# A change to a kernel

A Trainium2 kernel in raw Bass. Each change is traced through the code before it is run; then its result is given, and at the end why.

## The inputs

From the reference program:

~~~python
D_MODEL = 1024
BATCH = 1
SEQ = 256
DEPTH = 2
CHUNK = 64
N_A_LAYERS = DEPTH // 2
N_B_LAYERS = DEPTH - N_A_LAYERS
SSM_EXPAND = 2
D_INNER = SSM_EXPAND * D_MODEL
SSM_HEAD_DIM = 64
SSM_HEADS = D_INNER // SSM_HEAD_DIM
SSM_GROUPS = 8
SSM_HEADS_PER_GROUP = SSM_HEADS // SSM_GROUPS
D_STATE = 128
D_CONV = 4
CONV_DIM = D_INNER + 2 * SSM_GROUPS * D_STATE
D_IN_PROJ = 2 * D_INNER + 2 * SSM_GROUPS * D_STATE + SSM_HEADS
DT_MIN = 1e-3
DT_MAX = 1e-1
SB_HEADS = 16
SB_HEAD_DIM = D_MODEL // SB_HEADS
SB_WIDTH = SB_HEADS * SB_HEAD_DIM
Q_BLOCK = 128
D_FF = 4 * D_MODEL
DEEPNORM_ALPHA = (2 * DEPTH) ** 0.25
DEEPNORM_BETA = (8 * DEPTH) ** -0.25
LN_EPS = 1e-5
RMS_EPS = 1e-5
DEPTH_2 = 1
H_A = 8
HD_A = 64
W_A = H_A * HD_A
MOBA_BLOCK = 256
MOBA_TOPK = 3
Q_CHUNK = 64
NUM_BUCKETS = 32
MAX_EXACT = NUM_BUCKETS // 2
MAX_DISTANCE = 128
H_B = 4
HD_B = 128
W_B = H_B * HD_B
CONV_K = 4
DN_CHUNK = 64
N_GROUPS = 4
EXPERTS_PER_GROUP = 8
TOPK_IN_GROUP = 2
D_FF_EXPERT = 256
def setup_inputs(seed=0):
    out = dict(first_inputs(seed))
    for name, value in second_inputs(seed + 1).items():
        if name != "x":
            out[name + "_2"] = value
    return out
def setup_inputs(seed=0):
    import zlib
    import numpy as np
    out = dict(_drawn_inputs(seed))
    spreads = {}
    factors = {'ssm_conv_b': 3.473,
     'rel_bias_2': 3.225,
     'final_norm_w_2': 7.716,
     'norm1_w_2': 8.0,
     'norm2_w_2': 5.204,
     'b_mod_2': 3.135,
     'onorm_w_2': 8.0,
     'b_rg_2': 8.0,
     'b_re_2': 45.626}
    for name, (base, spread) in spreads.items():
        noise = np.random.default_rng([zlib.crc32(name.encode()), seed]).standard_normal(out[name].shape)
        drawn = base * np.exp(spread * noise) if base else spread * noise
        out[name] = jnp.asarray(drawn.astype(out[name].dtype))
    for name, factor in factors.items():
        out[name] = (out[name] * factor).astype(out[name].dtype)
    return out
~~~

## The kernel

This version passes the check below. Parts that the changes do not touch are left out, as marked.

~~~python
from contextlib import ExitStack
import concourse.bass as bass
from concourse import mybir
F32 = mybir.dt.float32
F32R = mybir.dt.float32r
ACT = mybir.ActivationFunctionType
ALU = mybir.AluOpType
AX_X = mybir.AxisListType.X
P = 128
T = 256
TT = T // P
D = 1024
# ... lines 13 to 16 left out
EPS2 = 1e-6
# ... lines 18 to 39 left out
CONST = {}
_n = 0
for _name, _count in [("ident", 128), ("anti", 128), ("triu_ones", 256), ("mask_neg", 256), ("later", 128),
# ... lines 43 to 82 left out
PLACE = {u: p for p, u in enumerate(ORDER)}
# ... lines 84 to 97 left out
    return at(f"mlp{m}", max(2 * e - 1, 0))
def mlp_down_at(m, e):
    return at(f"mlp{m}", 2 * e + 2 if e < CHUNKS - 1 else 31)
def kq_at(i):
    return at(("k", "q")[i % 2], i // 2)
O_BANKS = ((5, 1), (0, 3))
DENSE = (4, 3)
LAST_BANKS = ((5, 6), (0, 1))
OUT_BANKS = ((1, 7), (2, 3))
X_BANKS = (4, 0, 2, 3)
DT_AFTER = 9
def unit_half(t, c):
    return t[:, :].rearrange("p (k f) -> p k f", k=KD)[:, :, c * P:(c + 1) * P]
def wait(eng, sem, value):
    if isinstance(value, int) and value <= 0:
        return
    eng.wait_ge(sem, value)
class Steps:
    def __init__(self, eng, sem):
        self.eng, self.sem, self.n = eng, sem, 0
# ... lines 118 to 121 left out
def build(nc, x, weights, small, consts, levels, onehot, cols, rows, ln_rows, rms_rows, b_mod, rel_bias, out):
    with ExitStack() as ctx:
# ... lines 124 to 128 left out
        PS = ctx.enter_context(nc.psum_tensor("banks", [P, 8, 512], F32))
# ... lines 130 to 142 left out
        ident = const[:, slice(*CONST["ident"])]
        anti = const[:, slice(*CONST["anti"])]
        triu_ones = const[:, slice(*CONST["triu_ones"])]
        triu, ones = triu_ones[:, 0:128], triu_ones[:, 128:256]
        mask_neg = const[:, slice(*CONST["mask_neg"])]
        later = const[:, slice(*CONST["later"])]
        before = const[:, slice(*CONST["before"])]
# ... lines 150 to 155 left out
        mhalf = tiny[:, 34:42]
# ... lines 157 to 217 left out
        mx, nmx, sums, l2r = (tiny2[:, 16 * n:16 * n + 16] for n in range(4))
# ... lines 219 to 221 left out
        gdec = tiny[:, 88:96]
        ncum = tiny[:, 96:104]
        necum = tiny[:, 104:112]
        ecum = tiny[:, 112:120]
        rn = mem("l2_rstd", 96, [P, 8, T])
# ... lines 227 to 269 left out
        S = Signals()
# ... lines 271 to 277 left out
        def _(sp):
# ... lines 279 to 281 left out
            for u, (name, n) in enumerate(ORDER):
# ... lines 283 to 288 left out
                if u == 3:
                    sp.dma_start(small_raw[:, :], small).then_inc(S["const_in"], 16)
                    sp.dma_start(row[:, :], rows.to_broadcast([P, ROWS_W])).then_inc(S["const_in"], 16)
# ... lines 292 to 299 left out
        def _(act):
# ... lines 301 to 317 left out
            def softplus(n, ready, before=0):
                act.wait_ge(S[ready[0]], ready[1])
                step(A(st[:, 0:n], sx[:, 0:n], ACT.Abs))
                A(st[:, 0:n], st[:, 0:n], ACT.Exp, scale=-1.0).then_inc(S[ready[2]], 1)
                act.wait_ge(S[ready[2]], before + 1)
                A(sw[:, 0:n], st[:, 0:n], ACT.Ln, bias=1.0).then_inc(S[ready[2]], 1)
# ... lines 324 to 333 left out
            for n in range(16):
                act.wait_ge(S["unit_done"], at("in", n) + 1)
                for c in range(2):
                    ct = 2 * n + c
                    A(acc[n % 2][:, c, :], PS[:, n % 4, c * T:(c + 1) * T], ACT.Identity,
                      bias=cc["conv_b"][:, ct:ct + 1], scale=cc["conv_w"][:, 4 * ct + 3:4 * ct + 4]
# ... lines 340 to 346 left out
                if n == DT_AFTER + 2:
                    act.preload_act_table_set("natural_log_exp_and_others")
                    step(A(rr["a_log"], rr["a_log"], ACT.Exp))
# ... lines 350 to 355 left out
            act.wait_ge(S["small_mm"], 1 + 1)
# ... lines 357 to 366 left out
            def decay(hp):
# ... lines 368 to 373 left out
                A(dec[hp % 3][:, :, :], dec[hp % 3][:, :, :], ACT.Exp).then_inc(S["exp_done"], 1)
# ... lines 375 to 453 left out
            def kq_read(i, bank):
                act.wait_ge(S["unit_done"], kq_at(i) + 1)
                dst, scale = ((kT, 1.0), (qT, 0.125))[i % 2]
                A(dst[:, i // 2 * 2:i // 2 * 2 + 2, :], PS[:, bank, :].rearrange("p (c t) -> p c t", c=2),
                  ACT.Copy, scale=scale).then_inc(S["kq_read"], 1)
# ... lines 459 to 464 left out
            def soft(p):
# ... lines 466 to 471 left out
                step(A(a, a, ACT.Exp, scale=-1.0))
                A(a, a, ACT.Ln, bias=1.0).then_inc(S["att_read"], 1)
            def weights_of(p):
                act.wait_ge(S["att_normed"], p + 1)
                A(wbuf[p % 2][:, :, :], wbuf[p % 2][:, :, :], ACT.Exp).then_inc(S["att_weight"], 1)
            act.preload_act_table_set("natural_log_exp_and_others")
# ... lines 478 to 525 left out
            act.wait_ge(S["small_read"], 2 + 1)
            A(beta.rearrange("p (t n) -> p t n", t=TT), bg[:, :, 0:4], ACT.Sigmoid).then_inc(S["small_act"], 1)
            act.preload_act_table_set("natural_log_exp_and_others")
            step(A(rr["a_log2"], rr["a_log2"], ACT.Exp))
            softplus(8, ("small_read", 4, "dt_exp"), 2)
            for n in range(4):
# ... lines 532 to 534 left out
                if n < 2:
                    A(qaT[:, 2 * n:2 * n + 2, :], x, ACT.Copy, scale=0.125).then_inc(S["qk_read"], 1)
# ... lines 537 to 539 left out
            def conv2_first(n):
                act.wait_ge(S["unit_done"], at("conv2", n) + 1)
                for c in range(2):
                    w = cc["conv2_w"][:, 4 * (2 * n + c) + 3:4 * (2 * n + c) + 4]
                    A(qkvT[:, 2 * n + c, :], PS[:, 6 + n % 2, c * T:(c + 1) * T], ACT.Copy, scale=w
                      ).then_inc(S["conv_first"], 1)
                split(at("conv2", n) + AHEAD)
            def conv2_silu(n):
                act.wait_ge(S["conv_done"], 16 + n + 1)
                A(qkvT[:, 2 * n:2 * n + 2, :], qkvT[:, 2 * n:2 * n + 2, :], ACT.Silu).then_inc(S["silu_done"], 1)
                if n < 4:
                    act.wait_ge(S["silu_done"], 16 + n + 1)
                    act.wait_ge(S["h_saved"], 16)
                    A(rn[:, 2 * n:2 * n + 2, :], qkvT[:, 2 * n:2 * n + 2, :], ACT.Square).then_inc(S["l2_sq"], 1)
            def gate_sigmoid(c):
                act.wait_ge(S["unit_done"], at("gate", 2 * c + 1) + 1)
                for t in range(TT):
                    A((gate_a, gate_b)[c // 2][:, t, 512 * (c % 2):512 * (c % 2) + 512], PS[:, 6 + t, :], ACT.Sigmoid
                      ).then_inc(S["gate_read"], 1)
# ... lines 559 to 565 left out
            def s_exp(n):
                act.wait_ge(S["att_top"], SB_PAIRS + n + 1)
                wait(act, S["att_second"], SB_PAIRS + n - 1)
                for c, (b, e) in enumerate(((0, P), (P, 384))):
                    A(prob[n % 2][:, b:e], zbuf[n % 2][:, b:e][:, ::-1], ACT.Exp, bias=nmx[:, 2 * n + c:2 * n + c + 1],
# ... lines 571 to 577 left out
                if n % 2 == 1 and n >= 3:
                    ya_high((n - 3) // 2)
                if n in CONV_IN_HEAD:
                    conv2_first(CONV_IN_HEAD[n])
                for i in SILU_IN_HEAD.get(n, ()):
                    conv2_silu(i)
# ... lines 584 to 589 stand in the diff
                act.wait_ge(S["dec_arg"], t + 1)
                d = LT[:, 4 * t:4 * t + 4, :]
                A(d, d, ACT.Exp).then_inc(S["dec_exp"], 1)
            gate_sigmoid(0)
            for t in range(TT):
                act.wait_ge(S["n_tr"], t + 1)
# ... lines 596 to 636 left out
            for t in range(TT):
                A(route[:, 1, t, 0:4], lg[:, t, 0:4], ACT.Exp, bias=rsc[:, 2 + t:3 + t], accum_out=rsc[:, 4 + t:5 + t]
                  ).then_inc(S["small_act"], 1)
            act.wait_ge(S["rt_max"], 2)
            A(rsc[:, 10:12], rsc[:, 10:12], ACT.Exp).then_inc(S["small_act"], 1)
# ... lines 642 to 685 left out
            act.wait_ge(S["small_read"], 6 + 1)
# ... lines 687 to 698 left out
        def _(pe):
# ... lines 700 to 740 left out
            def to_T_tile(r, t, source, ready, banks):
                for half in range(2):
                    pe.wait_ge(S["h_half"], ready + 2 * t + half + 1)
                    for c in range(4):
                        d = (4 * half + c) * P
                        last = pe.transpose(tr_bank(0, banks + t + 2 * half)[:, c, :], source[:, t, d:d + P], ident)
                    last.then_inc(S["tr_done"], 1)
            def to_T(r, source, ready, banks=4):
                for n in range(4):
# ... lines 750 to 752 left out
                    for c in range(4):
                        last = pe.transpose(tr_bank(n, banks + n)[:, c, :], source[:, t, (k + c) * P:(k + c + 1) * P],
                                            ident)
# ... lines 756 to 771 left out
            def small_columns(b, rows, n):
                for t in range(TT):
                    last = pe.transpose(PS[:, b, T + 64 * t:T + 64 * t + n], rows[:, t * P:(t + 1) * P],
                                        ident[0:n, 0:n])
# ... lines 776 to 784 left out
            for n in range(16):
# ... lines 786 to 790 left out
                if n == DT_AFTER + 1:
                    pe.wait_ge(S["narrow_sb"], 1)
                    small_columns(4, dt_rows, 32).then_inc(S["small_mm"], 1)
            da = da_all.rearrange("p (t n) -> p t n", t=TT)
            pe.wait_ge(S["da_done"], 1)
            mm(PS[:, 5, 0:32], triu, da[:, 0, :], start=True, stop=True)
            mm(PS[:, 5, 32:64], ones, da[:, 0, :], start=True, stop=False)
            mm(PS[:, 5, 32:64], triu, da[:, 1, :], start=False, stop=True)
            mm(PS[0:32, 6, 0:T], da[:, 0, :], triu_ones, start=True, stop=False)
            mm(PS[0:32, 6, P:T], da[:, 1, :], triu, start=False, stop=True).then_inc(S["small_mm"], 1)
            def x_rows(n):
                pe.wait_ge(*(S["conv_done"], 13 + n) if n < 4 else (S["x_read"], n - 3))
                t, k = n // 4, 4 * (n % 4)
                for c in range(4):
                    last = pe.transpose(tr_bank(n, X_BANKS[n % 4])[:, c, :], xbcT[:, k + c, t * P:(t + 1) * P], ident)
# ... lines 806 to 817 left out
            pe.wait_ge(S["small_read"], 2)
# ... lines 819 to 824 left out
            def running(hp):
                wait(pe, S["d_read"], hp - 1)
                for c in range(2):
                    o, one = PS[:, 2 + hp % 2, c * T:(c + 1) * T], pick[:, 2 * hp + c:2 * hp + c + 1].to_broadcast([32, P])
# ... lines 829 to 839 left out
            def group_sums(g):
                pe.wait_ge(S["sq_done"], g + 1)
                wait(pe, S["yn_done"], 2 * g)
                for t in range(TT):
                    for c in range(2):
                        last = mm(PS[:, 6, t:t + 1], ysq[:, c, t * P:(t + 1) * P], ones[:, 0:1],
                                  start=c == 0, stop=c == 1)
                last.then_inc(S["ms_done"], 1)
            def group_scale(g):
                pe.wait_ge(S["y_rstd"], g + 1)
                for t in range(TT):
                    last = mm(PS[:, 6, T + t * P:T + (t + 1) * P],
                              yrs[:, 2 * g + t:2 * g + t + 1].to_broadcast([P, P]), ident, start=True, stop=True)
# ... lines 853 to 896 left out
            def mod_sum(i, bank, parts=range(4)):
                for c in parts:
                    mm(PS[:, bank + c, :], ones, mod[:, 2 * i + c // 2, 512 * (c % 2):512 * (c % 2) + 512], start=True,
                       stop=True).then_inc(S["mod_sum"], 1)
            def mlp(m, r, between):
# ... lines 902 to 909 left out
                def rows_to_T(t):
                    pe.wait_ge(S["sq2_done"], CHUNKS * m + t + 1)
                    for c in range(4):
                        last = pe.transpose(tr_bank(0, 2 + t)[:, c, :], sbuf[t][:, c * P:(c + 1) * P], ident)
# ... lines 914 to 966 left out
            def sb_scores(p):
# ... lines 968 to 974 left out
                for c in range(2):
                    own = PS[:, 2 * (p % 2) + c, :].rearrange("p (n k) -> p n k", k=P)[:, 0:3:2, :]
                    last = mm(own, ident_r[:, :], past_r[:, :].rearrange("p (o k) -> p o k", o=1).to_broadcast([P, 2, P]),
                              start=False, stop=True)
                last.then_inc(S["att_scores"], 1)
            def sb_sums(p):
                pe.wait_ge(S["att_top"], p + 1)
                wait(pe, S["att_normed"], p)
                for c in range(2):
                    o, n = PS[:, 6 + c, :], nbuf[p % 2][:, c, :]
                    mm(o[:, 0:T], later, n[:, 0:T], start=True, stop=False)
                    mm(o[:, P:T], ones, n[:, T:T + P], start=False, stop=True)
# ... lines 987 to 1053 left out
            mm(PS[0:H_A, 0, 0:TABLE_W], relb[:, :], tabs[:, 0:TABLE_W], start=True, stop=True
               ).then_inc(S["small_mm"], 1)
# ... lines 1056 to 1062 left out
            for n in range(4):
                unit_T(at(("qa", "ka")[n // 2], n % 2), hT, [PS[:, n, c * T:(c + 1) * T] for c in range(2)])
                if n == 0:
                    pe.wait_ge(S["narrow_sb"], 2)
                    small_columns(4, bg_rows, 8).then_inc(S["small_mm"], 1)
# ... lines 1068 to 1074 left out
            def gate_tile(n, t):
# ... lines 1076 to 1078 left out
                elif n % 2 == 0 and t == 0:
                    pe.wait_ge(S["gate_read"], 2 * c)
# ... lines 1081 to 1090 left out
            def s_probT(n):
                pe.wait_ge(S["att_normed"], SB_PAIRS + n + 1)
                wait(pe, S["att_read"], SB_PAIRS + n - 1)
                for c in range(3):
                    last = pe.transpose(tr_bank(0, 2 + n % 2)[:, c, :], prob[n % 2][:, c * P:(c + 1) * P], ident)
# ... lines 1096 to 1104 left out
            pe.wait_ge(S["small_read"], 2 + 1)
# ... lines 1106 to 1111 left out
            for n in range(H_A):
                for i in range(half, half + CONV_HALVES[n]):
                    conv2_half(i)
                half += CONV_HALVES[n]
                s_probT(n)
                if n < H_A - 2:
                    s_scores(n + 2)
                if n >= 1:
# ... lines 1120 to 1135 stand in the diff
                    last = mm(PS[:, 4 + t, n * P:(n + 1) * P], gdec[:, 4 * t + n:4 * t + n + 1].to_broadcast([P, P]),
# ... lines 1137 to 1151 stand in the diff
            def tile(n, t):
                return qkvT[:, n, t * P:(t + 1) * P]
            for t in range(TT):
                for n in range(H_B):
                    last = mm(tr_bank(0, t)[:, n, :], tile(4 + n, t), tile(4 + n, t), start=True, stop=True)
                last.then_inc(S["kk_mm"], 1)
# ... lines 1158 to 1163 left out
            for b, n0, t in ((4, 8, 0), (5, 8, 1), (0, 4, 0)):
                pe.wait_ge(*(S["kk_read"], 1) if b == 0 else (S["dec_arg"], b - 3))
                for n in range(H_B):
                    last = pe.transpose(tr_bank(0, b)[:, n, :], tile(n0 + n, t), ident)
                last.then_inc(S["vk_tr"], 1)
            for t in range(TT):
                pe.wait_ge(S["kk_masked"], t + 1)
                pe.wait_ge(*(S["kk_read"], 2) if t == 0 else (S["vk_read"], 1))
                for n in range(H_B):
                    last = pe.transpose(tr_bank(0, (1, 4)[t])[:, n, :], Ub[:, 4 * t + n, :], ident)
# ... lines 1174 to 1177 left out
            for t in range(TT):
                pe.wait_ge(S["m_read"], t + 1)
                for n in range(H_B):
                    last = pe.transpose(tr_bank(0, 2 + t)[:, n, :], Ub[:, 4 * t + n, :], ident)
# ... lines 1182 to 1188 left out
            for m in range(1, 7):
                for t in range(TT):
# ... lines 1191 to 1193 left out
                    if m >= 2:
                        wait(pe, S["xt_copied"], 2 * (m - 2) + t - 1)
                        for n in range(H_B):
                            last = pe.transpose(tr_bank(0, 4 + t)[:, n, :], Xi[:, 4 * t + n, :], ident)
# ... lines 1198 to 1225 left out
            for t in range(TT):
                for n in range(H_B):
                    last = pe.transpose(tr_bank(0, 4 + t)[:, n, :], ob[:, t, n * P:(n + 1) * P], ident)
# ... lines 1229 to 1232 left out
            pe.wait_ge(S["gate_read"], 8)
# ... lines 1234 to 1265 left out
            logits(1).then_inc(S["small_mm"], 1)
# ... lines 1267 to 1271 left out
            mm(PS[:, 2, 4:8], ones, oh[:, 0, :], start=True, stop=False)
            mm(PS[:, 2, 4:8], before, oh[:, 1, :], start=False, stop=True)
            mm(PS[:, 2, 8:12], ones, oh[:, 0, :], start=True, stop=False)
            mm(PS[:, 2, 8:12], ones, oh[:, 1, :], start=False, stop=True).then_inc(S["small_mm"], 1)
# ... lines 1276 to 1285 left out
            def moe(nt):
# ... lines 1287 to 1291 left out
                def transposes(e):
# ... lines 1293 to 1303 left out
                    for t in range(nt):
                        for c in range(2):
                            last = pe.transpose(PS[:, 2, (nt * c + t) * P:(nt * c + t + 1) * P],
                                                ubuf[e % 2][:, 256 * t + c * P:256 * t + (c + 1) * P], ident)
# ... lines 1308 to 1319 left out
                def scatter_last():
                    pe.wait_ge(S["sc_read"], 6)
                    for c in range(2):
                        pe.wait_ge(S["yg_lo"], 6 + c + 1)
                        for t in range(TT):
                            for n, part in enumerate((ygh, ygl)):
# ... lines 1326 to 1328 left out
                def scatter_half(g, t):
# ... lines 1330 to 1332 left out
                    for c in range(2):
                        pe.wait_ge(S["yg_lo"], 2 * g + c + 1)
                        for n, part in enumerate((ygh, ygl)):
# ... lines 1336 to 1341 left out
                if nt == 1:
# ... lines 1343 to 1347 left out
                    last.then_inc(S["small_mm"], 1)
                    for g in range(4):
                        for t in range(TT):
                            o = (g % 2) * T + t * P
                            last = pe.transpose(PS[:, 5 + g // 2, o:o + P], gather[:, g, t, :], ident)
# ... lines 1353 to 1380 left out
            pe.wait_ge(S["small_read"], 6 + 1)
# ... lines 1382 to 1387 left out
        def _(dve):
            tt, ts, stt = dve.tensor_tensor, dve.tensor_scalar, dve.scalar_tensor_tensor
# ... lines 1390 to 1406 left out
            def softplus(out, n, s, before=0):
                dve.wait_ge(s, before + 1)
                step(ts(su[:, 0:n], st[:, 0:n], 1.0, None, ALU.add))
                step(ts(sv[:, 0:n], su[:, 0:n], -1.0, None, ALU.add))
# ... lines 1411 to 1414 left out
                step(tt(sv[:, 0:n], sv[:, 0:n], sw[:, 0:n], ALU.add))
                step(stt(out, sx[:, 0:n], 0.0, sv[:, 0:n], ALU.max, ALU.add))
# ... lines 1417 to 1426 left out
            for n in range(16):
                dve.wait_ge(S["conv_first"], 2 * n + 2)
                for c in range(2):
                    for b in range(1, 4):
                        k = 4 * (2 * n + c) + 3 - b
                        a = acc[n % 2][:, c, b:T]
                        last = stt(a, PS[:, n % 4, c * T:(c + 1) * T - b], cc["conv_w"][:, k:k + 1], a, ALU.mult,
                                   ALU.add)
# ... lines 1435 to 1437 left out
                if n == DT_AFTER + 3:
                    softplus(dt_all, 64, S["dt_exp"])
                    stt(da_all.rearrange("p (t n) -> p t n", t=TT), dt_all.rearrange("p (t n) -> p t n", t=TT), -1.0,
                        rr["a_log"].rearrange("p (o n) -> p o n", o=1).to_broadcast([P, TT, 32]), ALU.mult, ALU.mult
                        ).then_inc(S["da_done"], 1)
                if n < 15:
                    split(at("in", n) + AHEAD)
                if n == DT_AFTER + 1:
                    dve.wait_ge(S["small_mm"], 1)
                    tt(sx.rearrange("p (t n) -> p t n", t=TT),
                       PS[:, 4, T:T + 128].rearrange("p (t n) -> p t n", t=TT)[:, :, 0:32],
                       rr["dt_bias"].rearrange("p (o n) -> p o n", o=1).to_broadcast([P, TT, 32]), ALU.add
                       ).then_inc(S["dt_read"], 1)
            dve.wait_ge(S["small_mm"], 1 + 1)
            ts(ncs, PS[:, 5, 0:64], -1.0, None, ALU.mult).then_inc(S["small_read"], 1)
            dve.wait_ge(S["csT_done"], 1)
            tt(csT_lo[:, :], PS[0:32, 6, 0:T], csT_hi[:, :].bitcast(F32), ALU.subtract).then_inc(S["small_read"], 1)
            for n in range(8):
                t, k = n // 4, 4 * (n % 4)
                dve.wait_ge(S["xtr_done"], n + 1)
                tt(X[:, t, k * P:(k + 4) * P].rearrange("p (n d) -> p n d", d=64),
                   PS[:, X_BANKS[n % 4], :].rearrange("p (n d) -> p n d", d=64),
                   dt_all[:, 32 * t + 2 * k:32 * t + 2 * k + 8].rearrange("p (n o) -> p n o", o=1
                                                                         ).to_broadcast([P, 8, 64]),
# ... lines 1462 to 1464 left out
            def decay_arg(hp):
                dve.wait_ge(S["csb_done"], hp + 1)
                wait(dve, S["y_done"], hp - 2)
                for c in range(2):
                    n, o = 2 * hp + c, PS[:, 2 + hp % 2, c * T:(c + 1) * T]
                    stt(dec[hp % 3][:, c, 0:T], o, ncs[:, n:n + 1], mask_neg, ALU.add, ALU.add)
                    last = stt(dec[hp % 3][:, c, T:T + P], o[:, P:T], ncs[:, 32 + n:33 + n], mask_neg[:, 0:P],
                               ALU.add, ALU.add)
                last.then_inc(S["d_read"], 1)
            def skip(hp):
                dve.wait_ge(S["y_done"], hp + 1)
                wait(dve, S["yg_done"], hp - 1)
                stt(ysk[hp % 2][:, :], xbcT[:, hp, :], cc["skip"][:, hp:hp + 1], PS[:, 4 + hp % 2, 0:T], ALU.mult,
                    ALU.add).then_inc(S["y_read"], 1)
            def mean_square(g):
                dve.wait_ge(S["ms_done"], g + 1)
                ts(yrs[:, 2 * g:2 * g + 2], PS[:, 6, 0:2], 1.0 / 256, RMS_EPS, ALU.mult, ALU.add
                   ).then_inc(S["ms_read"], 1)
            def y_norm(g):
                dve.wait_ge(S["ms_wide"], g + 1)
                for c in range(2):
                    ct = 2 * g + c
                    stt(zT[:, ct, :], zT[:, ct, :], cc["norm_w"][:, ct:ct + 1], PS[:, 6, T:2 * T], ALU.mult,
# ... lines 1488 to 1526 left out
            def ln_sum(r, t, last_unit, banks, parts=(0, 1)):
# ... lines 1528 to 1530 left out
                for c, s in halves()[parts[0]:parts[-1] + 1]:
                    b = (OUT_BANKS if r == 0 else O_BANKS)[c][t] if r in (0, 2) else banks + 2 * c + t
                    last = stt(pre[:, t, s], h[:, t, s], ALPHA, PS[:, b, :], ALU.mult, ALU.add)
                step(last)
            def ln_stats(t):
# ... lines 1536 to 1539 left out
                ts(veps[:, t:t + 1], mv[:, t, 1:2], LN_EPS, None, ALU.add).then_inc(S["ln_var"], 1)
            def ln_gain(r, t):
                dve.wait_ge(S["row_in"], 16 * r + 16)
                step(stt(pre[:, t, :], pre[:, t, :], mv[:, t, 0:1], ln_row[:, 0, :], ALU.subtract, ALU.mult))
            def ln_bias(r, t):
                dve.wait_ge(S["ln_rstd"], TT * r + t + 1 if r < 3 else 6 + 2 * t + 1)
                for c, s in halves():
                    stt(h[:, t, s], pre[:, t, s], rstd[:, t:t + 1], ln_row[:, 1, s], ALU.mult, ALU.add
# ... lines 1548 to 1599 left out
            def mod_part(n):
# ... lines 1601 to 1603 left out
                for s in range(4):
                    c = 4 * (u % 2) + s
                    last = stt(a, mraw[n % 2][:, s, :], cc["c"][:, c:c + 1], a, ALU.mult, ALU.add)
# ... lines 1607 to 1620 left out
            dve.tensor_copy(ident_r[:, :], ident).then_inc(S["sb_const"], 1)
            ts(past_r[:, :], before, -1.0, -NEG, ALU.add, ALU.mult).then_inc(S["sb_const"], 1)
# ... lines 1623 to 1630 left out
            def negative(p):
                dve.wait_ge(S["att_read"], p + 1)
                wait(dve, S["att_second"], p - 1)
                stt(nbuf[p % 2][:, :, :], scores_of(p), 0.0, abuf[p % 2][:, :, :], ALU.max, ALU.add
# ... lines 1635 to 1664 left out
            def norm_gain(r):
                dve.wait_ge(S["rms_rows_in"], 32)
                dve.wait_ge(S["mod_read"], 4 if r == 0 else 12)
                step(stt(mod[:, 3 * r + 1, :], mod[:, 3 * r + 1, :], 1.0, rms_row[r][:, :], ALU.add, ALU.mult))
            def rms_gain(r, t):
                step(tt((hn0, hn)[r][:, t, :], h[:, t, :], mod[:, 3 * r + 1, :], ALU.mult))
            def rms_mean(r, t):
                dve.wait_ge(S["rms_sq"], TT * r + t + 1)
                ts(veps[:, t:t + 1], ms8[:, t:t + 1], 1.0 / D, EPS2, ALU.mult, ALU.add).then_inc(S["ln_var"], 1)
            def rms_shift(r, t):
                dve.wait_ge(S["ln_rstd"], 6 + 2 * t + 2 if r == 0 else 10 + t + 1)
                for c, s in halves():
                    x = (hn0, hn)[r][:, t, s]
                    stt(x, x, rstd[:, t:t + 1], mod[:, 3 * r, s], ALU.mult, ALU.add
# ... lines 1679 to 1699 left out
            dve.wait_ge(S["small_mm"], 2 + 1)
# ... lines 1701 to 1705 left out
            dve.wait_ge(S["small_mm"], 3 + 1)
            dve.tensor_copy(bg, PS[:, 4, T:T + 128].rearrange("p (t n) -> p t n", t=TT)[:, :, 0:8]
                            ).then_inc(S["small_read"], 1)
            dve.wait_ge(S["small_read"], 2 + 1)
            tt(sx[:, 0:8].rearrange("p (t n) -> p t n", t=TT), bg[:, :, 4:8],
               rr["dt_bias2"].rearrange("p (o n) -> p o n", o=1).to_broadcast([P, TT, 4]), ALU.add
               ).then_inc(S["small_read"], 1)
            softplus(gdec, 8, S["dt_exp"], 2)
            stt(gdec.rearrange("p (t n) -> p t n", t=TT), gdec.rearrange("p (t n) -> p t n", t=TT), -1.0,
                rr["a_log2"].rearrange("p (o n) -> p o n", o=1).to_broadcast([P, TT, 4]), ALU.mult, ALU.mult
                ).then_inc(S["da_done"], 1)
# ... lines 1717 to 1719 left out
            def conv2_taps(n):
                dve.wait_ge(S["conv_first"], 32 + 2 * n + 2)
                for c in range(2):
                    for b in range(1, 4):
                        k = 4 * (2 * n + c) + 3 - b
                        a = qkvT[:, 2 * n + c, b:T]
                        last = stt(a, PS[:, 6 + n % 2, c * T:(c + 1) * T - b], cc["conv2_w"][:, k:k + 1], a, ALU.mult,
                                   ALU.add)
# ... lines 1728 to 1730 left out
            def s_max(n):
                dve.wait_ge(S["att_scores"], SB_PAIRS + n + 1)
                wait(dve, S["att_weight"], SB_PAIRS + 2 * n - 2)
                for c, (a, b) in enumerate(((0, P), (P, 384))):
                    last = dve.tensor_tensor_reduce(zbuf[n % 2][:, a:b], PS[:, n % 2, a:b], hank[:, n, 0:b - a], 1.0,
                                                    -3.0e38, ALU.add, ALU.max, mx[:, 2 * n + c:2 * n + c + 1])
                step(last)
                ts(nmx[:, 2 * n:2 * n + 2], mx[:, 2 * n:2 * n + 2], -1.0, None, ALU.mult).then_inc(S["att_top"], 1)
# ... lines 1739 to 1747 left out
            for n in range(H_A):
                dve.wait_ge(S["att_weight"], SB_PAIRS + 2 * n + 2)
                step(dve.reciprocal(sums[:, 2 * n:2 * n + 2], sums[:, 2 * n:2 * n + 2]))
                for c, (a, b) in enumerate(((0, P), (P, 384))):
                    last = ts(prob[n % 2][:, a:b], prob[n % 2][:, a:b], sums[:, 2 * n + c:2 * n + c + 1], None,
# ... lines 1753 to 1760 left out
                    s_max(n + 2)
                if n in CONV_IN_HEAD:
                    unsplit = CONV_IN_HEAD[n]
                    conv2_taps(unsplit)
            split(at("conv2", unsplit) + AHEAD)
            ya_low(3)
# ... lines 1767 to 1775 stand in the diff
                for n in range(H_B):
                    m = 4 * t + n
                    last = stt(LT[:, m, :], tr_bank(0, 4 + t)[:, n, :], ncum[:, m:m + 1], mask_neg[:, 0:P], ALU.add,
                               ALU.add)
                last.then_inc(S["dec_arg"], 1)
            dve.wait_ge(S["small_act"], 1 + 1)
# ... lines 1782 to 1790 stand in the diff
                dve.wait_ge(S["kk_mm"], t + 1)
                dve.wait_ge(S["dec_exp"], t + 1)
                b = slice(4 * t, 4 * t + 4)
                tt(Ub[:, b, :], tr_bank(0, t), LT[:, b, :], ALU.mult).then_inc(S["kk_read"], 1)
            for t in range(TT):
                dve.wait_ge(S["qk_mm"], t + 1)
# ... lines 1797 to 1802 left out
            tt(kd[:, :, :], tr_bank(0, 0), LT[:, 0:4, P - 1:P].to_broadcast([P, 4, P]), ALU.mult
# ... lines 1804 to 1809 left out
            def wide(m):
                return m.rearrange("p (o n) -> p o n", o=1).to_broadcast([P, 4, P])
            dve.wait_ge(S["m_read"], TT)
            for t in range(TT):
                b = slice(4 * t, 4 * t + 4)
                step(tt(Xi[:, b, :], Ub[:, b, :], wide(lev[:, 7, :]), ALU.mult))
                step(tt(Xi[:, b, :], wide(ident), Xi[:, b, :], ALU.subtract))
            for t in range(TT):
# ... lines 1818 to 1820 left out
                tt(XiT[:, b, :], wide(ident), XiT[:, b, :], ALU.subtract).then_inc(S["x_upd"], 1)
# ... lines 1822 to 1829 left out
            for n in range(H_B):
                last = stt(R[:, n, :], tr_bank(0, 0)[:, n, :], necum[:, 4 + n:5 + n], v1[:, n, :], ALU.mult, ALU.add)
# ... lines 1832 to 1835 left out
            for n in range(H_B):
                o = ob[:, 1, n * P:(n + 1) * P]
                last = stt(o, tr_bank(0, 1)[:, n, :], ecum[:, 4 + n:5 + n], o, ALU.mult, ALU.add)
# ... lines 1839 to 1843 left out
            ts(rs8, rs8, 1.0 / P, EPS2, ALU.mult, ALU.add).then_inc(S["o_stat"], 1)
# ... lines 1845 to 1847 left out
            step(tt(o8, o8, rr["onorm"].rearrange("p (o n) -> p o n", o=1).to_broadcast([P, 8, P]), ALU.mult))
# ... lines 1849 to 1862 left out
            def mix(t):
# ... lines 1864 to 1867 left out
                for c, s in halves():
                    tt(mm_a[:, t, s], mm_a[:, t, s], gate_b[:, t, s], ALU.add).then_inc(S["h_half"], 1)
# ... lines 1870 to 1875 left out
            def residual(t):
# ... lines 1877 to 1881 left out
                tt(h[:, t, :], h[:, t, :], pre[:, t, :], ALU.add).then_inc(S["res_done"], 1)
# ... lines 1883 to 1893 left out
            tile_low(6, 1, 0)
            plain_splits("wout2", 1, 2)
            def over(v, n):
                return v.rearrange("p (t o) -> p t o", o=1).to_broadcast([P, TT, n])
            def first_best(dst, v, best, tmp, n):
                step(tt(dst, v, over(best, n), ALU.is_equal))
# ... lines 1900 to 1906 stand in the diff
            dve.wait_ge(S["small_read"], 5 + 1)
            step(dve.reduce_max(rsc[:, 0:2], lg[:, :, 0:4], axis=AX_X))
            ts(rsc[:, 2:4], rsc[:, 0:2], -1.0, None, ALU.mult).then_inc(S["rt_max"], 1)
            oh_g, leg, oh1, oh2 = route[:, 0, :, 0:4], route[:, 2, :, :], route[:, 3, :, :], route[:, 4, :, :]
            first_best(oh_g, lg[:, :, 0:4], rsc[:, 0:2], rsc[:, 6:8], 4)
            for t in range(TT):
                g4 = oh_g[:, t, :].rearrange("p (g o) -> p g o", o=1).to_broadcast([P, 4, 8])
# ... lines 1914 to 1918 left out
            step(stt(leg, oh1, NEG, leg, ALU.mult, ALU.add))
# ... lines 1920 to 1923 left out
            step(ts(rsc[:, 12:14], rsc[:, 10:12], 1.0, None, ALU.add))
            step(tt(rsc[:, 12:14], rsc[:, 12:14], rsc[:, 4:6], ALU.mult))
            step(dve.reciprocal(rsc[:, 12:14], rsc[:, 12:14]))
            step(tt(rsc[:, 10:12], rsc[:, 10:12], rsc[:, 12:14], ALU.mult))
            step(tt(oh1, oh1, over(rsc[:, 12:14], 8), ALU.mult))
            step(tt(oh2, oh2, over(rsc[:, 10:12], 8), ALU.mult))
            step(tt(oh1, oh1, oh2, ALU.add))
            for t in range(TT):
                g4 = oh_g[:, t, :].rearrange("p (g o) -> p g o", o=1).to_broadcast([P, 4, 8])
# ... lines 1933 to 1939 stand in the diff
            def select(g):
                for t in range(TT):
                    n = 4 * t + g
                    last = ts(gather[:, g, t, :], slots[:, :], place[:, n:n + 1], route[:, 0, t, g:g + 1], ALU.is_equal,
                              ALU.mult)
                if g in (0, 3):
# ... lines 1946 to 1948 left out
            dve.wait_ge(S["small_read"], 6 + 1)
            def moe(nt):
# ... lines 1951 to 1954 left out
                def gated(e):
                    for t in range(nt):
# ... lines 1957 to 1959 left out
                        stt(ubuf[e % 2][:, s], PS[:, e % 2 if nt == 1 else t, 256:512], w, gbuf[e % 2][:, s],
                            ALU.mult, ALU.mult).then_inc(S["gu_done"], 1)
                def gated_dense():
                    for t in range(TT):
                        dve.wait_ge(S["g_silu"], t + 1)
                        s = slice(256 * t, 256 * t + 256)
                        stt(ubuf[0][:, s], PS[:, DENSE[t], 256:512], comb[:, t, 0:1], gbuf[0][:, s], ALU.mult, ALU.mult
# ... lines 1967 to 1984 left out
                def add_half(g, t):
                    dve.wait_ge(S["sc_mm"], 2 * g + t + 1)
                    a = h[:, t, :].rearrange("p (c n) -> p c n", c=2)
                    tt(a, a, PS[:, 5:7, :], ALU.add).then_inc(S["sc_read"], 1)
                if nt == 1:
                    for g in range(1, 4):
                        select(g)
                    gated_dense()
                    plain_splits("wout2", 1, 3)
                    group_low(0, 0)
                    group_low(0, 1, 0)
                    dve.wait_ge(S["small_mm"], 8 + 1)
                    dve.tensor_copy(slot_comb[:, :], PS[:, 2, 0:32]).then_inc(S["slot_read"], 1)
                    dve.wait_ge(S["slot_read"], 1)
                else:
                    gated_dense()
                    plain_splits("wout2", 1, 3)
                for e in range(EXPERTS + 1):
                    g, n = divmod(e, 8)
                    if nt == 1 and g and n == 1:
                        group_y(g - 1)
# ... lines 2006 to 2020 left out
                if nt == 1:
                    last_y()
                    y_low(3)
                    for c, s in halves():
                        for t in range(TT):
                            dve.wait_ge(S["sc_last"], 2 * c + t + 1)
                            tt(h[:, t, s], h[:, t, s], PS[:, LAST_BANKS[t][c], :], ALU.add).then_inc(S["moe_done"], 1)
                else:
# ... lines 2029 to 2032 left out
                    for c, s in halves():
                        for t in range(TT):
                            tt(h[:, t, s], h[:, t, s], pre[:, t, s], ALU.add).then_inc(S["moe_done"], 1)
# ... lines 2036 to 2040 left out
            for t in range(TT):
                dve.wait_ge(S["rms_sq"], 2 * TT + TT + t + 1)
                tt(ms8[:, 2 * t:2 * t + 1], ms8[:, 2 * t:2 * t + 1], ms8[:, 2 * t + 1:2 * t + 2], ALU.add
                   ).then_inc(S["ms_sum"], 1)
                dve.wait_ge(S["ms_sum"], t + 1)
                ts(veps[:, t:t + 1], ms8[:, 2 * t:2 * t + 1], 1.0 / D, EPS2, ALU.mult, ALU.add).then_inc(S["ln_var"], 1)
            for t in range(TT):
                dve.wait_ge(S["ln_rstd"], 12 + t + 1)
                dve.wait_ge(S["final_in"], 16)
                for s in [slice(0, D)] if t == 0 else [slice(0, 512), slice(512, D)]:
                    stt(fin[:, t, s], h[:, t, s], rstd[:, t:t + 1], final_row[:, s], ALU.mult, ALU.mult
# ... lines 2052 to 2057 stand in the diff
                pool.wait_ge(S["y_read"], hp + 1)
                pool.wait_ge(S["z_done"], hp // 2 + 1)
                pool.tensor_tensor(zT[:, hp, :], ysk[hp % 2][:, :], zT[:, hp, :], ALU.mult).then_inc(S["yg_done"], 1)
            def y_rstd(g):
                pool.wait_ge(S["ms_read"], g + 1)
                a = yrs[:, 2 * g:2 * g + 2]
                pool.tensor_tensor(a, a, mhalf[:, 0:2], ALU.pow).then_inc(S["y_rstd"], 1)
            for hp in range(PAIRS):
# ... lines 2066 to 2068 left out
                pool.tensor_tensor(d, d, cbs[hp // 2 % 2][:, :].rearrange("p (o n) -> p o n", o=1
                                                                          ).to_broadcast([P, 2, 384]),
# ... lines 2071 to 2083 left out
            def rstd_of(first, tiles=(0, 1)):
                for n, t in enumerate(tiles):
                    pool.wait_ge(S["ln_var"], first + n + 1)
                    pool.tensor_tensor(rstd[:, t:t + 1], veps[:, t:t + 1], mhalf[:, 0:1], ALU.pow
                                       ).then_inc(S["ln_rstd"], 1)
            def layer_norm(r):
                wait(pool, S["h_half"], 4 * r)
                pool.dma_start(ln_row[:, :, :].rearrange("p a d -> p (a d)"),
                               ln_rows[r:r + 1, :].to_broadcast([P, 2 * D])).then_inc(S["row_in"], 16)
# ... lines 2093 to 2106 left out
            pool.dma_start(rms_row[0][:, :], rms_rows[:, 0:D].to_broadcast([P, D])).then_inc(S["rms_rows_in"], 16)
# ... lines 2108 to 2111 left out
            pool.dma_start(rms_row[1][:, :], rms_rows[:, D:2 * D].to_broadcast([P, D])).then_inc(S["rms_rows_in"], 16)
            layer_norm(3)
            pool.dma_start(h_dram.rearrange("(t p) d -> p t d", p=P), h[:, :, :]).then_inc(S["h_saved"], 16)
            pool.wait_ge(S["tab_sb"], 1)
            pool.dma_start(table_dram[:, 0:TABLE_W - 1], tabs[0:H_A, TABLE_W:2 * TABLE_W - 1]).then_inc(S["tab_out"], 16)
            pool.wait_ge(S["tab_out"], 16)
            pool.wait_ge(S["h_half"], 16 + 4)
            pool.dma_start(hank[:, :, :], bass.AP(table_dram, 0, [[1, P], [TABLE_W, H_A], [1, T]])
# ... lines 2120 to 2127 stand in the diff
                pool.wait_ge(S["kk_read"], t + 1)
                a = Ub[:, 4 * t:4 * t + 4, :]
                pool.tensor_tensor(a, a, wide(before), ALU.mult).then_inc(S["kk_masked"], 1)
            pool.wait_ge(S["vk_read"], 3)
            pool.wait_ge(S["lev_in"], 16)
            for m in range(1, 7):
# ... lines 2134 to 2141 left out
            pool.tensor_tensor(rs8, rs8, mhalf, ALU.pow).then_inc(S["o_rstd"], 1)
# ... lines 2143 to 2148 left out
            pool.dma_start(final_row[:, :], rms_rows[:, 2 * D:3 * D].to_broadcast([P, D])).then_inc(S["final_in"], 16)
# ... lines 2150 to 2245 left out
~~~

## The check

Each version is built for the chip and then run in the instruction-level simulator with its race detector on. The run must end, and the outputs must be finite and agree with the reference within bounds. A version can fail by a data race, a semaphore race, a deadlock, NaN or inf, wrong values, a read of memory that it has not written, or a refusal by the build. The simulator fills memory that was never written with NaN and refuses most reads of bytes that still belong to an earlier tile.

## Change 1, to the kernel above

~~~diff
--- before.py
+++ after.py
@@ -584,6 +584,15 @@
             conv2_silu(4)
             conv2_silu(5)
             ya_high(3)
+            act.preload_act_table_set("natural_log_exp_and_others")
+            act.wait_ge(S["l2_eps"], 1)
+            for n in range(4):
+                act.wait_ge(S["l2_bc"], n + 1)
+                last = A(rn[:, 2 * n:2 * n + 2, :], PS[:, n, :].rearrange("p (c t) -> p c t", c=2), ACT.Ln,
+                         bias=l2r[:, 0:1])
+            step(last)
+            for n in range(4):
+                A(rn[:, 2 * n:2 * n + 2, :], rn[:, 2 * n:2 * n + 2, :], ACT.Exp, scale=-0.5).then_inc(S["l2_rstd"], 1)
             act.wait_ge(S["small_read"], 4 + 1)
             A(ecum, ncum, ACT.Exp, scale=-1.0).then_inc(S["small_act"], 1)
             for t in range(TT):
@@ -1120,16 +1129,15 @@
                     s_values(n - 1)
             gate_tile(0, 0)
             s_values(H_A - 1)
-            for n in range(8):
-                pe.wait_ge(S["l2_sq"], n // 2 + 1)
-                for t in range(TT):
-                    last = mm(PS[:, 0, 2 * n + t:2 * n + t + 1], rn[:, n, t * P:(t + 1) * P], ones[:, 0:1],
-                              start=True, stop=True)
-            last.then_inc(S["small_mm"], 1)
+            for n in range(4):
+                pe.wait_ge(S["l2_sq"], n + 1)
+                mm(PS[:, n, :], ones, rn[:, 2 * n:2 * n + 2, :].rearrange("p k t -> p (k t)"), start=True, stop=True
+                   ).then_inc(S["l2_bc"], 1)
             pe.wait_ge(S["da_done"], 2)
             pe.wait_ge(S["att_oT_lo"], SB_PAIRS + 4)
-            for t in range(TT):
-                last = mm(PS[:, 1, 4 * t:4 * t + 4], triu, gdec[:, 4 * t:4 * t + 4], start=True, stop=True)
+            pe.wait_ge(S["gate_read"], 2)
+            for t in range(TT):
+                last = mm(PS[:, 6, 4 * t:4 * t + 4], triu, gdec[:, 4 * t:4 * t + 4], start=True, stop=True)
             last.then_inc(S["small_mm"], 1)
             for t in range(TT):
                 for n in range(H_B):
@@ -1137,15 +1145,6 @@
                               triu, start=True, stop=True)
                 last.then_inc(S["gb_mm"], 1)
             gate_tile(0, 1)
-            pe.wait_ge(S["l2_rstd"], 1)
-            pe.wait_ge(S["small_read"], 4 + 1)
-            for n in range(8):
-                b = (0, 1, 2, 3)[n // 2]
-                for t in range(TT):
-                    last = mm(PS[:, b, (n % 2) * T + t * P:(n % 2) * T + (t + 1) * P],
-                              l2r[:, 2 * n + t:2 * n + t + 1].to_broadcast([P, P]), ident, start=True, stop=True)
-                if n % 2 == 1:
-                    last.then_inc(S["l2_bc"], 1)
             gate_tile(1, 0)
             gate_tile(1, 1)
             pe.wait_ge(S["l2_done"], 4)
@@ -1767,9 +1766,7 @@
             def per(v, n=P):
                 return v.rearrange("p (n o) -> p n o", o=1).to_broadcast([P, v.shape[1], n])
             dve.wait_ge(S["small_mm"], 4 + 1)
-            ts(l2r, PS[:, 0, 0:16], EPS2, None, ALU.add).then_inc(S["l2_ms"], 1)
-            dve.wait_ge(S["small_mm"], 5 + 1)
-            ts(ncum, PS[:, 1, 0:8], -1.0, None, ALU.mult).then_inc(S["small_read"], 1)
+            ts(ncum, PS[:, 6, 0:8], -1.0, None, ALU.mult).then_inc(S["small_read"], 1)
             dve.wait_ge(S["small_read"], 4 + 1)
             for t in range(TT):
                 dve.wait_ge(S["gb_mm"], t + 1)
@@ -1782,9 +1779,9 @@
             step(ts(necum, ecum, -1.0, None, ALU.mult))
             dve.wait_ge(S["silu_done"], 16 + 4)
             for n in range(4):
-                dve.wait_ge(S["l2_bc"], n + 1)
+                dve.wait_ge(S["l2_rstd"], n + 1)
                 a = qkvT[:, 2 * n:2 * n + 2, :]
-                stt(a, a, 128.0 ** -0.5 if n < 2 else 1.0, PS[:, n, :].rearrange("p (c t) -> p c t", c=2), ALU.mult,
+                stt(a, a, 128.0 ** -0.5 if n < 2 else 1.0, rn[:, 2 * n:2 * n + 2, :], ALU.mult,
                     ALU.mult).then_inc(S["l2_done"], 1)
             dve.wait_ge(S["small_act"], 1)
             for t in range(TT):
@@ -1900,7 +1897,7 @@
                 step(tt(dst, dst, rank[:, 0:n].rearrange("p (o n) -> p o n", o=1).to_broadcast([P, TT, n]), ALU.mult))
                 step(dve.reduce_max(tmp, dst, axis=AX_X))
                 step(tt(dst, dst, over(tmp, n), ALU.is_equal))
-            dve.wait_ge(S["small_mm"], 6 + 1)
+            dve.wait_ge(S["small_mm"], 5 + 1)
             tt(lg[:, :, :], PS[:, 0, 0:128].rearrange("p (t n) -> p t n", t=TT)[:, :, 0:36],
                rr["b_route"].rearrange("p (o n) -> p o n", o=1).to_broadcast([P, TT, 36]), ALU.add
                ).then_inc(S["small_read"], 1)
@@ -1933,7 +1930,7 @@
                 e4 = oh1[:, t, :].rearrange("p (o e) -> p o e", o=1).to_broadcast([P, 4, 8])
                 last = tt(comb[:, t, :].rearrange("p (g e) -> p g e", g=4), g4, e4, ALU.mult)
             last.then_inc(S["rt_done"], 1)
-            dve.wait_ge(S["small_mm"], 7 + 1)
+            dve.wait_ge(S["small_mm"], 6 + 1)
             step(dve.tensor_copy(place[:, 0:12], PS[:, 2, 0:12]))
             step(dve.reduce_max(place[:, 12:13], place[:, 8:12], axis=AX_X))
             dve.tensor_copy(most[:, :], place[:, 12:13]).then_inc(S["small_read"], 1)
@@ -2052,6 +2049,7 @@
                         ).then_inc(S["fin_ready"], 1)
         @block.gpsimd
         def _(pool):
+            pool.memset(l2r, EPS2).then_inc(S["l2_eps"], 1)
             pool.memset(mhalf, -0.5).then_inc(S["pool_init"], 1)
             pool.wait_ge(S["pool_init"], 1)
             def gated(hp):
@@ -2120,8 +2118,6 @@
                            ).then_inc(S["hank_in"], 16)
             pool.wait_ge(S["att_weight"], SB_PAIRS + 2 * H_A)
             pool.dma_start(lev[:, :, :].rearrange("p a b -> p (a b)"), levels).then_inc(S["lev_in"], 16)
-            pool.wait_ge(S["l2_ms"], 1)
-            pool.tensor_tensor(l2r, l2r, mhalf[:, 0:1].to_broadcast([P, 16]), ALU.pow).then_inc(S["l2_rstd"], 1)
             def wide(m):
                 return m.rearrange("p (o n) -> p o n", o=1).to_broadcast([P, 4, P])
             for t in range(TT):
~~~

### Trace

1. The diff, hunk by hunk.
- ACT, after `ya_high(3)`: adds a table preload, a wait on `l2_eps`, four Ln reads of PSUM banks 0 to 3 into `rn` with bias `l2r[:, 0:1]`, and four in-place Exp with increments of `l2_rstd`. This stands before `act.wait_ge(S["small_read"], 4 + 1)`.
- PE: the 16 column sums in bank 0 with a `small_mm` increment become four 512-column `ones` matmuls into banks 0 to 3, each incrementing `l2_bc`. The `gdec` cumulative sum moves from bank 1 to bank 6 behind a new `pe.wait_ge(S["gate_read"], 2)`.
- PE: the broadcast of `l2r` after `gate_tile(0, 1)` goes, with its waits on `l2_rstd` and `small_read`.
- DVE: the `l2r` evacuation goes, with one `small_mm` wait; `ncum` reads bank 6 at `small_mm` 5.
- DVE: the normalisation waits for `l2_rstd` n+1 and reads `rn`.
- DVE: two later `small_mm` waits fall, from 7 to 6 and from 8 to 7.
- Pool: adds a memset of `l2r` to EPS2 incrementing `l2_eps`; removes the pow and its `l2_ms` wait.

2. ACT addition: do its inputs arrive? The Ln for n waits `l2_bc` n+1. PE posts `l2_bc` 1 to 4 after `l2_sq` 1 to 4, and each `l2_sq` comes from `conv2_silu(n)` with n < 4. The printed `conv2_silu(4)` and `conv2_silu(5)` precede the new block. The calls for 0 to 3 are not all printed, but the old PE wait for `l2_sq` up to 4 had to be met before ACT reached its `small_read` wait. No cycle here.

3. Ln values: bank n holds, on every partition, the sum over 128 partitions of `rn` for two tiles of 256 tokens, 512 fp32, which is exactly one bank. The old code formed the column sum in 0:16, added EPS2, then raised it to -0.5. The new one forms exp(-0.5·ln(sum + EPS2)), the same function. `l2r` is a 16-wide slice of `tiny2` and column 0 holds EPS2. ACT's `S["l2_eps"]` wait orders the memset before the read.

4. Does ACT overwrite `rn` while PE still reads it? The Ln for n writes tiles 2n and 2n+1 only after `l2_bc` n+1, attached to the matmul that read exactly those tiles. `step(last)` stands between the Ln group and the Exp group. Its body is left out; the surrounding uses put it between dependent instructions. The DVE multiply reads `rn` after `l2_rstd` n+1. The read is ordered.

5. Banks 0 to 3 before the new matmuls: scores used banks 0 and 1 (`PS[:, n % 2, a:b]` in `s_max`), and `s_probT` used banks 2 and 3. For the last head, n = 7, the score bank is 1 and its transpose bank is 3. `s_probT(7)` waits `att_normed` for head 7, which follows `s_max(7)` on DVE through `att_top` and `att_weight`. The evacuation of bank 3 must precede `s_values(7)`, whose wait lines are left out. Nothing printed contradicts that order.

6. PE, the moved cumulative sum. The order on PE is now:
 `gate_tile(0, 0)`
 `s_values(H_A - 1)`
 four `l2_bc` matmuls
 `pe.wait_ge(S["da_done"], 2)`, `pe.wait_ge(S["att_oT_lo"], SB_PAIRS + 4)`
 `pe.wait_ge(S["gate_read"], 2)`
 cumulative sum, then `small_mm`
 `gb_mm` group, `gate_tile(0, 1)`, `gate_tile(1, 0)`, `gate_tile(1, 1)`.
Who raises `gate_read` to 2? The printed increment is in `gate_sigmoid(c)`, once for each t in range(2). Thus chunk 0 gives 1 and 2, and chunk 3 ends at 8, which agrees with the later `pe.wait_ge(S["gate_read"], 8)`. The PE line in `gate_tile`, `pe.wait_ge(S["gate_read"], 2 * c)`, also gives chunk 0 as the source of the first two.

7. When can `gate_sigmoid(0)` run? Its first line is `act.wait_ge(S["unit_done"], at("gate", 2 * c + 1) + 1)`, with c = 0: gate unit 1 must be finished. Unit 1 is worked by `gate_tile(1, 0)` and `gate_tile(1, 1)`, which PE issues after the blocked wait. PE's stream is in order, so neither is issued. The value 2 needs unit 1, and unit 1 needs the value 2. The wait closes on itself.

8. Is there a second way around? ACT reaches `gate_sigmoid(0)` only past `act.wait_ge(S["small_read"], 4 + 1)` and both `dec_arg` waits. `small_read` 5 comes from DVE's `ncum`, behind `dve.wait_ge(S["small_mm"], 4 + 1)`.

9. Count `small_mm` in the new code: `dt_rows` 1, cumulative `da` 2, the `relb` table 3, `bg_rows` 4, `gdec` 5. The fifth stands after the `gate_read` wait. So DVE, ACT and PE form a cycle by this route too, even if unit 1 were done. Could the wait be met by an earlier call? ACT's first printed call is the one after the `dec_exp` loop, and an earlier call of chunk 0 would still need unit 1. The suspicion stands.

10. Why bank 6 cannot be free there: `gate_tile(0, 0)` has put part of gate chunk 0 for t = 0 in bank 6, and ACT reads it as `PS[:, 6 + t, :]` only after unit 1 completes. The live contents of bank 6 and the new operand meet in one bank, and the added wait turns that clash into a stall before any overwrite.

11. Remaining `small_mm` waits. After 5, `logits(1)` gives 6 and the placement sums give 7, matching the changed waits 5 + 1 and 6 + 1. In `moe(nt)` with nt == 1, `last.then_inc(S["small_mm"], 1)` gives 8, but `dve.wait_ge(S["small_mm"], 8 + 1)` lies in no hunk and asks for 9. In the passing code the printed increments totalled 9, so the removed l2 increment leaves this wait one short. Whether the nt == 1 branch runs depends on `most`. If it runs, DVE stalls there.

12. Pool: `l2_eps` is incremented once and waited once. The removed pow was the only printed reader of `l2_ms`, whose increment went too. The removed PE wait on `l2_rstd` has its replacement on DVE with targets 1 to 4 against four Exp increments. These counts balance. The memset takes an SBUF operand, legal on GpSimd.

13. Ranking. The first fault met is PE's wait for `gate_read` 2, certain on every schedule, since its only printed source needs PE work behind it. The `small_mm` target of 9 is a second hang, later and branch dependent. No race or wrong number is reached before the first stall. The forecast is that PE, ACT and DVE stop waiting on each other in the second half's delta-rule preparation.

Verdict before the run: it deadlocks (chance of passing: 2 in 100).

### Result

The version deadlocked.

~~~text
DeadlockException: Deadlock detected!
simulate(): machine quiescent with 55 timeline(s) still parked — deadlock:
  core 0 I-15275: parked on SemWait { wait: SyncWait { sync_type: semaphore, id: 125, ant_name: Some("small_mm"), wait_mode: sem_ge_imm, wait_value: Some(5), wait_reg: None }, receive_overhead_ns: 7 }
  core 0 I-1653: parked on SemWait { wait: SyncWait { sync_type: semaphore, id: 157, ant_name: Some("small_read"), wait_mode: sem_ge_imm, wait_value: Some(5), wait_reg: None }, receive_overhead_ns: 8 }
  core 0 I-16574: parked on SemWait { wait: SyncWait { sync_type: semaphore, id: 218, ant_name: Some("kk_read"), wait_mode: sem_ge_imm, wait_value: Some(1), wait_reg: None }, receive_overhead_ns: 35 }
[cut]
~~~

## Trying a fix

Steps 6, 7 and 9 found it: DVE parks on `small_mm` 5, ACT on `small_read` 5, Pool on `kk_read` 1, all behind PE's `gate_read` 2; the message is cut before PE. Bank 1, read out by then, serves. Step 11's wait for 9 becomes 8.

~~~diff
--- before.py
+++ after.py
@@ -1136,7 +1136,7 @@
             pe.wait_ge(S["da_done"], 2)
             pe.wait_ge(S["att_oT_lo"], SB_PAIRS + 4)
-            pe.wait_ge(S["gate_read"], 2)
-            for t in range(TT):
-                last = mm(PS[:, 6, 4 * t:4 * t + 4], triu, gdec[:, 4 * t:4 * t + 4], start=True, stop=True)
+            pe.wait_ge(S["l2_rstd"], 1)
+            for t in range(TT):
+                last = mm(PS[:, 1, 4 * t:4 * t + 4], triu, gdec[:, 4 * t:4 * t + 4], start=True, stop=True)
             last.then_inc(S["small_mm"], 1)
             for t in range(TT):
@@ -1767,5 +1767,5 @@
                 return v.rearrange("p (n o) -> p n o", o=1).to_broadcast([P, v.shape[1], n])
             dve.wait_ge(S["small_mm"], 4 + 1)
-            ts(ncum, PS[:, 6, 0:8], -1.0, None, ALU.mult).then_inc(S["small_read"], 1)
+            ts(ncum, PS[:, 1, 0:8], -1.0, None, ALU.mult).then_inc(S["small_read"], 1)
             dve.wait_ge(S["small_read"], 4 + 1)
             for t in range(TT):
@@ -1991,5 +1991,5 @@
                     group_low(0, 0)
                     group_low(0, 1, 0)
-                    dve.wait_ge(S["small_mm"], 8 + 1)
+                    dve.wait_ge(S["small_mm"], 7 + 1)
                     dve.tensor_copy(slot_comb[:, :], PS[:, 2, 0:32]).then_inc(S["slot_read"], 1)
                     dve.wait_ge(S["slot_read"], 1)
~~~

ACT parked past its four Exps, so `l2_rstd` 1 comes without `small_read`; it follows every Ln read of bank 1, given that `step` waits as its uses suggest. DVE reads `ncum` before raising `l2_done` 4, which PE awaits before `kk_mm` rewrites bank 1. The cycle opens. The remaining risk is the longer life of `rn`, whose memory may be shared in left-out lines, and an unprinted `small_mm` count. A pass is likely. Chance of passing: 82 in 100.

The patched version passed the check.

The run confirms that the cycle is gone and that the new order raises no race; the patched version was not run on a chip. The patch cures the fault. It gives up the move to bank 6: PE's `gdec` sums stay in bank 1 and wait for ACT's Ln block and first Exp. The `7 + 1` wait stands under `nt == 1`, and nothing shown says that branch ran, so the recount, not the run, supports it.

## Why change 1 failed

An increment that a wait needs must not depend, directly or through other engines, on instructions that stand behind that wait in the waiting engine's order. The rule comes from the code. Before the change the `gdec` sums shared nothing with the gate tiles: they lay in bank 1, and PE's wait on `small_read` kept the broadcasts off that bank until `ncum` had been read. A chip would hang too, because the cycle is in the program's own semaphores; not run.

The trace in hindsight. The forecast of a deadlock was right. Steps 6 and 7 decided it, and steps 8 and 9 gave the second way round; all four hold. Step 11's recount holds as well: nine printed increments before the change, eight after, with `8 + 1` untouched. The patched version has `7 + 1`, but the first run stopped before that wait. Step 5 rested on left-out `s_values` lines and step 4 on the unseen body of `step`; the passing run fits both readings without testing either alone.

To carry over. When a new wait is added, as here with a PSUM result that moves to another bank, find the instruction that raises that semaphore to the awaited count and check that nothing it needs, directly or through other engines, is issued later on the waiting engine. When an increment of a counted semaphore is removed, lower every wait whose count included it, those inside branches too.
